# A change to a kernel

A Trainium2 kernel in Tile. Each change is traced through the code before it is run; then its result is given, and at the end why.

## The inputs

From the reference program:

~~~python
D_MODEL = 2048
BATCH = 1
SEQ = 512
DEPTH = 1
CHUNK = 64
QBLOCK = 128
FOX_HEADS = 16
FOX_HEAD_DIM = 64
FOX_WIDTH = FOX_HEADS * FOX_HEAD_DIM
MLA_HEADS = 8
MLA_NOPE_DIM = 128
MLA_ROPE_DIM = 64
MLA_V_DIM = 128
MLA_Q_LORA = 512
MLA_KV_LORA = 256
MLA_QK_DIM = MLA_NOPE_DIM + MLA_ROPE_DIM
MLA_WIDTH = MLA_HEADS * MLA_V_DIM
ROPE_THETA = 10000.0
D_FF = 4 * D_MODEL
LN_EPS = 1e-5
RMS_EPS = 1e-6
N_ADA = 6
IN_SPLITS = (3 * FOX_WIDTH, FOX_HEADS, MLA_Q_LORA, MLA_KV_LORA, MLA_ROPE_DIM, D_MODEL, D_MODEL)
D_IN = sum(IN_SPLITS)
kernel_name = 'hybrid_fox_mla_sqrelu_block'
_drawn_inputs = setup_inputs
def setup_inputs(seed: int = 0) -> dict:
    key = jax.random.key(seed)
    ks = jax.random.split(key, 24)
    beta = (8.0 * DEPTH) ** -0.25
    f32 = jnp.float32
    def nrm(k, shape, fan_in, mult=1.0):
        return jax.random.normal(k, shape, f32) * (fan_in ** -0.5) * mult
    def gain(k, shape):
        return 1.0 + 0.02 * jax.random.normal(k, shape, f32)
    def bias(k, shape):
        return 0.02 * jax.random.normal(k, shape, f32)
    return {
        'x': jax.random.normal(ks[0], (BATCH, SEQ, D_MODEL), f32),
        'c': jax.random.normal(ks[1], (BATCH, D_MODEL), f32),
        'w_ada': nrm(ks[2], (DEPTH, D_MODEL, N_ADA * D_MODEL), D_MODEL),
        'b_ada': bias(ks[3], (DEPTH, N_ADA * D_MODEL)),
        'w_in': nrm(ks[4], (DEPTH, D_MODEL, D_IN), D_MODEL),
        'b_forget': jax.random.uniform(ks[5], (DEPTH, FOX_HEADS), f32, minval=1.0, maxval=5.0),
        'g_q_norm': gain(ks[6], (DEPTH, MLA_Q_LORA)),
        'w_q_up': nrm(ks[7], (DEPTH, MLA_Q_LORA, MLA_HEADS * MLA_QK_DIM), MLA_Q_LORA),
        'g_kv_norm': gain(ks[8], (DEPTH, MLA_KV_LORA)),
        'w_kv_up': nrm(ks[9], (DEPTH, MLA_KV_LORA, MLA_HEADS * (MLA_NOPE_DIM + MLA_V_DIM)), MLA_KV_LORA),
        'w_branch_fox': nrm(ks[10], (DEPTH, FOX_WIDTH, D_MODEL), FOX_WIDTH),
        'w_branch_mla': nrm(ks[11], (DEPTH, MLA_WIDTH, D_MODEL), MLA_WIDTH),
        'w_out': nrm(ks[12], (DEPTH, D_MODEL, D_MODEL), D_MODEL, beta),
        'ln1_g': gain(ks[13], (DEPTH, D_MODEL)),
        'ln1_b': bias(ks[14], (DEPTH, D_MODEL)),
        'w_mlp_up': nrm(ks[15], (DEPTH, D_MODEL, D_FF), D_MODEL),
        'w_mlp_down': nrm(ks[16], (DEPTH, D_FF, D_MODEL), D_FF, beta),
        'ln2_g': gain(ks[17], (DEPTH, D_MODEL)),
        'ln2_b': bias(ks[18], (DEPTH, D_MODEL)),
    }
def setup_inputs(seed=0):
    import zlib
    import numpy as np
    out = dict(_drawn_inputs(seed))
    spreads = {}
    factors = {'g_q_norm': 8.0,
     'w_q_up': 3.512,
     'g_kv_norm': 8.0,
     'ln1_g': 2.758,
     'ln1_b': 2.81,
     'ln2_g': 2.83,
     'ln2_b': 2.843}
    for name, (base, spread) in spreads.items():
        noise = np.random.default_rng([zlib.crc32(name.encode()), seed]).standard_normal(out[name].shape)
        drawn = base * np.exp(spread * noise) if base else spread * noise
        out[name] = __import__('jax').numpy.asarray(drawn.astype(out[name].dtype))
    for name, factor in factors.items():
        out[name] = (out[name] * factor).astype(out[name].dtype)
    return out
~~~

## The kernel

This version passes the check below. Parts that the changes do not touch are left out, as marked.

~~~python
import math
from contextlib import ExitStack
import numpy as np
import concourse.bass as bass
import concourse.tile as tile
from concourse import mybir
from concourse._compat import with_exitstack
F32 = mybir.dt.float32
F32R = mybir.dt.float32r
BF16 = mybir.dt.bfloat16
AF = mybir.ActivationFunctionType
ALU = mybir.AluOpType
AX = mybir.AxisListType
P = 128
S = 512
D = 2048
KT = D // P
NT = S // P
FH = 16
FW = 1024
QL = 512
KVL = 256
RD = 64
MH = 8
DFF = 4 * D
LN_EPS = 1e-5
RMS_EPS = 1e-6
ALPHA = 2.0**0.25
MLA_SCALE = 192.0**-0.5
RB = 3
HB = 4
BIG = 1.0e37
HUGE = 3.0e38
NFB = DFF // 512
OFF_V = 2048
OFF_CQ = 3088
OFF_GA = 3920
OFF_GB = 5968
CONST_F32 = 4 * P + S + S
CONST_BF = 4 * P
def host_constants():
# ... lines 42 to 55 left out
    ).astype(np.float32)
    ang = (pos[:, None] * inv_freq[None, :]).astype(np.float32)
    cos = np.cos(ang).astype(np.float32).T
    sin = np.sin(ang).astype(np.float32).T
# ... lines 60 to 62 left out
    b[:, 0:P] = np.eye(P)
    b[:, P : 2 * P] = np.where(idx[None, :] <= idx[:, None], 0.0, BIG)
    b[:, 2 * P : 3 * P] = np.where(idx[None, :] // 64 <= idx[:, None] // 64, 0.0, BIG)
    b = b[:, : 3 * P]
    return c, b.astype(mybir.dt.np(BF16))
def f(t):
    return t.bitcast(F32)
@with_exitstack
def tile_block(
# ... lines 72 to 81 left out
    g_kv_norm,
    w_kv_up,
    w_branch_fox,
    w_branch_mla,
# ... lines 86 to 95 left out
):
    nc = tc.nc
    PSUM = bass.MemoryType.PSUM
    def pool(name, bufs=1, side="left", space=None):
        st = ExitStack()
        kw = {} if space is None else {"space": space}
        if space is None:
            kw["side"] = side
        p = st.enter_context(tc.tile_pool(name=name, bufs=bufs, reuse_waits="tile", **kw))
        return p, st
    def dram(shape, name):
        return tc.dram_tile(list(shape), F32, name=name)
    gate_d = [dram([P, S], f"gate_d{i}") for i in range(2 * KT)]
    ada_d = [dram([1, 512], f"ada_d{i}") for i in range(8)]
# ... lines 110 to 115 left out
    cc = cp.tile([P, 4 * P], F32, name="cc")
    nc.sync.dma_start(cc, const_f[:, 0 : 4 * P])
    ident = cc[:, 0:P]
    tri = cc[:, P : 2 * P]
    ones = cc[:, 2 * P : 3 * P]
    rotm = cc[:, 3 * P : 4 * P]
    cb = cp.tile([P, 3 * P], BF16, name="cb")
    nc.gpsimd.dma_start(cb, const_b)
    identb = cb[:, 0:P]
    mask_fox = cb[:, P : 2 * P]
    mask_mla = cb[:, 2 * P : 3 * P]
    cols = cp.tile([P, P], F32, name="cols")
    cols2 = cp.tile([P, 8], F32, name="cols2")
    g1c, b1c = cols[:, 96:112], cols[:, 112:128]
    csil = cp.tile([P, KT], F32, name="csil")
    sh2 = cp.tile([P, KT], F32, name="sh2")
    sc2 = cp.tile([P, KT], F32, name="sc2")
    ga2 = cp.tile([P, KT], F32, name="ga2")
    ba2 = cp.tile([P, KT], F32, name="ba2")
    bfb = cp.tile([P, FH], F32, name="bfb")
    b_row = b_ada[0:1, :]
    def bank(name, tag="m", bufs=2, pl=None):
        return (pl or ps).tile([P, 512], F32, name=name, tag=tag, bufs=bufs)
    def gbanks(name, pl=None):
        return [bank(f"{name}_{j}", "g", 6, pl) for j in range(4)]
    def wload(src, nk, ncol, heads=None, out=None):
        raw = wp.tile([P, 1024], F32, name="raw", tag="raw", bufs=RB)
        rv = raw[:, : nk * ncol].rearrange("p (k c) -> p k c", k=nk)
        nc.sync.dma_start(rv, src.rearrange("(k p) c -> p k c", p=P))
        whs, wls = [], []
        for k in range(nk):
            if out is None:
                hi = wp.tile([P, 512], F32R, name="whi", tag="whi", bufs=HB)[:, :ncol]
                lo = wp.tile([P, 512], F32R, name="wlo", tag="wlo", bufs=HB)[:, :ncol]
            else:
                hi, lo = out[k]
            if heads is None:
                parts = [(rv[:, k], hi, lo)]
            else:
                nh, a, b = heads
                s4 = rv[:, k].rearrange("p (h c) -> p h c", h=nh)
                parts = []
                for o0, c0, cw in ((0, 0, a), (nh * a, a, b)):
                    d = [t[:, o0 : o0 + nh * cw].rearrange("p (h c) -> p h c", h=nh) for t in (hi, lo)]
                    parts.append((s4[:, :, c0 : c0 + cw], d[0], d[1]))
            for r_, h_, l_ in parts:
                nc.scalar.copy(h_, r_)
                nc.vector.tensor_sub(l_, r_, f(h_))
            whs.append(hi)
            wls.append(lo)
        return whs, wls
    def mm3(o, ah, al, bh, bl, start, stop):
        nc.tensor.matmul(o, ah, bh, start=start, stop=False)
        nc.tensor.matmul(o, ah, bl, start=False, stop=False)
        nc.tensor.matmul(o, al, bh, start=False, stop=stop)
    def group_fm(w, c0, ncol, acts, kts, name, done, pl=None, cols_=slice(0, S)):
        hold = {}
        def step(i):
            if i == 0:
                hold["b"] = gbanks(name, pl)
            ks = kts[i : i + 2]
            nk = len(ks)
            wh, wl = wload(w[ks[0] * P : (ks[-1] + 1) * P, c0 : c0 + ncol], nk, ncol)
            fin = i + nk == len(kts)
            todo = [(j, kk) for j in range(4) for kk in range(nk)]
            if i + nk < len(kts):
                todo.sort(key=lambda z: z[1])
            for j, kk in todo:
                ah, al = acts[ks[kk]]
                cs = slice(j * P, (j + 1) * P)
                mm3(
                    hold["b"][j][:, cols_], wh[kk][:, cs], wl[kk][:, cs], ah[:, cols_], al[:, cols_],
                    i + kk == 0, fin and kk == nk - 1,
                )
            if fin:
                done(hold["b"])
        return [lambda i=i: step(i) for i in range(0, len(kts), 2)]
    def group_tm(w, c0, ncol, acts, kts, name, done, pl=None, toks=range(NT), spread=1):
        hold = {}
        n = len(kts)
        def step(i):
# ... lines 197 to 199 left out
            ks = kts[i : i + 2]
            nk = len(ks)
            hold["w"].append((i, *wload(w[ks[0] * P : (ks[-1] + 1) * P, c0 : c0 + ncol], nk, ncol)))
            if i // 2 >= n // 2 - spread and i + 2 < n:
                return
            todo = [(b_, ic, kk) for b_ in range(len(toks)) for ic in range(len(hold["w"])) for kk in range(nk)]
            if i + 2 < n:
                todo.sort(key=lambda z: z[1:])
            for b_, ic, kk in todo:
                i0, wh, wl = hold["w"][ic]
                ah, al = acts[kts[i0 + kk] - kts[0]]
                cs = slice(toks[b_] * P, (toks[b_] + 1) * P)
                mm3(
                    hold["b"][b_][:, :ncol], ah[:, cs], al[:, cs], wh[kk], wl[kk],
                    i0 + kk == 0, i0 + kk == n - 1,
                )
            hold["w"] = []
            if i + nk == n:
                done(hold["b"])
        return [lambda i=i: step(i) for i in range(0, n, 2)]
    def merge(*lists, lo=0.0, hi=1.0):
        order = []
        for n, l in enumerate(lists):
            b0, b1 = (lo, hi) if n else (0.0, 1.0)
            order += [(b0 + (i + 0.5) / len(l) * (b1 - b0), n, i) for i in range(len(l))]
        order.sort()
        for _, n, i in order:
            lists[n][i]()
    def rstd(pl, v, n, tag):
        y = pl.tile([P, n], F32, name=f"rs_y_{tag}")
        t = pl.tile([P, n], F32, name=f"rs_t_{tag}")
        nc.scalar.activation(y, v, AF.Sqrt)
        nc.vector.reciprocal(y, y)
        nc.vector.tensor_mul(t, y, y)
        nc.vector.scalar_tensor_tensor(t, t, -0.5, v, ALU.mult, ALU.mult)
        nc.vector.scalar_tensor_tensor(y, t, 1.5, y, ALU.add, ALU.mult)
        return y
    qk_p, st_qk = pool("qk")
    qT = [qk_p.tile([P, S], F32, name=f"qT{i}") for i in range(8)]
    kT = [qk_p.tile([P, S], F32, name=f"kT{i}") for i in range(8)]
    vp, st_v = pool("v")
    v = vp.tile([P, NT, FW], F32, name="v")
    zf = vp.tile([P, NT, FH], F32, name="zf")
    up_, st_u = pool("u", side="right")
    u = [
        (up_.tile([P, S], F32R, name=f"uh{k}"), up_.tile([P, S], F32R, name=f"ul{k}"))
# ... lines 246 to 249 left out
    craw = sp.tile([P, KT], F32, name="craw")
    nc.sync.dma_start(craw, c.rearrange("b (p k) -> (b p) k", p=P))
    rows = sp.tile([P, P], F32, name="rows")
# ... lines 253 to 255 left out
    rows2 = sp.tile([8, P], F32, name="rows2")
# ... lines 257 to 264 left out
    def gemv_steps(cols_at, w, holds, pms=None):
        def step(k0, nk):
            apl = ada_pool["p"]
            rvs = []
            for c0, hold in zip(cols_at, holds):
                if k0 == 0:
                    hold.append(apl.tile([P, 512], F32, name="acc", tag="acc", bufs=3))
                raw = apl.tile([P, 1024], F32, name="araw", tag="araw", bufs=4 if apl is ap_ else 3)
# ... lines 273 to 289 left out
        nk = 1024 // w
        return [lambda k0=k0: step(k0, nk) for k0 in range(0, KT, nk)]
    def gemv_cols(acc, w, n):
        pm = bank(n)
        for j in range(w // P):
            nc.tensor.matmul(
                pm[:, j : j + 1], acc[:, j * P : (j + 1) * P], ones[:, 0:1], start=True, stop=True
            )
        return pm
# ... lines 299 to 301 left out
    def x_step(ka, nk):
        xs = sp.tile([P, NT, 2 * P], F32, name="xs", tag="xs", bufs=2)[:, :, : nk * P]
        nc.sync.dma_start(xs, xv[:, :, ka * P : (ka + nk) * P])
        for kk in range(nk):
            px = bank(f"px{ka + kk}")
            for t in range(NT):
                nc.tensor.transpose(px[:, t * P : (t + 1) * P], xs[:, t, kk * P : (kk + 1) * P], ident)
            xT[ka + kk] = sp.tile([P, S], F32, name=f"xT{ka + kk}", tag="xT", bufs=8)
            nc.scalar.copy(xT[ka + kk], px)
    def mod_steps(bi):
        ka, kb = blocks[bi]
        w = (kb - ka) * P
        nk = kb - ka
# ... lines 315 to 320 left out
        def finish():
            scb = sp.tile([P, 4], F32, name="scb", tag="scb", bufs=2)
            shb = sp.tile([P, 4], F32, name="shb", tag="shb", bufs=2)
            if pms:
                for pm, acc, ofs, dst in ((pms[0], hs[0], KT, scb), (pms[1], hh[0], 0, shb)):
                    for j in range(nk):
                        nc.tensor.matmul(
                            pm[j][:, 0:1], acc[:, j * P : (j + 1) * P], ones[:, 0:1], start=False, stop=True
                        )
                        bc = cols[:, ofs + ka + j : ofs + ka + j + 1]
                        if ofs:
                            nc.vector.scalar_tensor_tensor(
                                dst[:, j : j + 1], pm[j][:, 0:1], 1.0, bc, ALU.add, ALU.add
                            )
                        else:
                            nc.vector.tensor_add(dst[:, j : j + 1], pm[j][:, 0:1], bc)
            else:
                pm = gemv_cols(hs[0], w, f"pms{bi}")
                nc.vector.scalar_tensor_tensor(
                    scb[:, :nk], pm[:, :nk], 1.0, cols[:, KT + ka : KT + kb], ALU.add, ALU.add
                )
                pm = gemv_cols(hh[0], w, f"pmh{bi}")
                nc.vector.tensor_add(shb[:, :nk], pm[:, :nk], cols[:, ka:kb])
            for kt in range(ka, kb):
                j = kt - ka
# ... lines 346 to 348 left out
                nc.vector.tensor_sub(u[kt][1], xT[kt], f(u[kt][0]))
        return steps + [finish]
    def qk_steps(bi):
        ka, kb = blocks[bi]
        steps = []
        for g in range(4):
            def done(banks, g=g):
                scale = -0.125 if g < 2 else 1.0
                for j, dst in enumerate((qT + kT)[4 * g : 4 * g + 4]):
                    if bi == 0:
                        nc.scalar.activation(dst, banks[j], AF.Copy, scale=scale)
                    elif j % 2 == 0:
                        tmp = sp.tile([P, S], F32, name="tmp", tag="tmp", bufs=2)
                        nc.scalar.activation(tmp, banks[j], AF.Copy, scale=scale)
                        nc.gpsimd.tensor_add(dst, dst, tmp)
                    else:
                        nc.vector.scalar_tensor_tensor(dst, banks[j], scale, dst, ALU.mult, ALU.add)
            steps += group_fm(w_in[0], g * 512, 512, u, list(range(ka, kb)), f"qk{bi}_{g}", done)
        return steps
    all_k = list(range(KT))
    v_upto = (0, 1)
    def v_steps(ka, kb):
        steps = []
        for g, (c0, cw) in enumerate(((0, 348), (348, 346), (694, 346))):
            def v_done(banks, g=g, c0=c0, cw=cw):
                c1 = min(c0 + cw, FW)
                for t in range(NT):
                    if ka == 0:
                        nc.scalar.copy(v[:, t, c0:c1], banks[t][:, : c1 - c0])
                    else:
                        nc.vector.tensor_add(v[:, t, c0:c1], banks[t][:, : c1 - c0], v[:, t, c0:c1])
                    if g == 2:
                        nc.vector.tensor_add(
                            zf[:, t, :], banks[t][:, FW - c0 : cw], bfb if ka == 0 else zf[:, t, :]
                        )
            steps += group_tm(
                w_in[0], OFF_V + c0, cw, u[ka:kb], all_k[ka:kb], f"v{ka}_{g}", v_done
            )
        return steps
    steps = mod_steps(0)
    merge(steps[:-1])
    pc = bank("pc")
    nc.tensor.transpose(pc[:, 0:P], rows, ident)
    nc.tensor.transpose(pc[:, P : P + 6], rows2[0:6, :], ident[0:6, 0:6])
    nc.vector.tensor_copy(cols, pc[:, 0:P])
    nc.vector.tensor_copy(cols2[:, 0:6], pc[:, P : P + 6])
    steps[-1]()
    for bi in range(len(blocks)):
        if bi + 1 < len(blocks):
            merge(
                qk_steps(bi) + (v_steps(*blocks[bi]) if bi in v_upto else []),
                mod_steps(bi + 1),
                hi=0.8,
            )
        else:
            merge(qk_steps(bi))
    merge(v_steps(4, KT))
    st_s.close()
    st_a.close()
    lp, st_l = pool("lat")
    cq = [
        (lp.tile([P, S], F32R, name=f"cqh{k}"), lp.tile([P, S], F32R, name=f"cql{k}")) for k in range(4)
    ]
    ckv = [
        (lp.tile([P, S], F32R, name=f"ckh{k}"), lp.tile([P, S], F32R, name=f"ckl{k}")) for k in range(2)
    ]
    krh = lp.tile([P, S], F32R, name="krh")
    krl = lp.tile([P, S], F32R, name="krl")
    rope = lp.tile([P, 2 * S], F32, name="rope")
    nc.gpsimd.dma_start(rope, const_f[:, 4 * P :])
    cosT, sinT = rope[:, 0:S], rope[:, S : 2 * S]
    ncum = lp.tile([P, NT, FH], F32, name="ncum")
    tp, st_t = pool("lat_tmp", side="right")
    at = [tp.tile([P, 896], F32, name=f"at{t}") for t in range(NT)]
    ss = tp.tile([P, 2, NT], F32, name="ss")
    for g in range(2):
        def a_done(banks, g=g):
            for t in range(NT):
                nc.scalar.copy(at[t][:, 416 * g : 416 * (g + 1)], banks[t][:, :416])
        merge(group_tm(w_in[0], OFF_CQ + 416 * g, 416, u, all_k, f"a{g}", a_done))
    e = tp.tile([P, NT, FH], F32, name="e")
    w1 = tp.tile([P, NT, FH], F32, name="w1")
    t1 = tp.tile([P, NT, FH], F32, name="t1")
    l1 = tp.tile([P, NT, FH], F32, name="l1")
# ... lines 433 to 445 left out
    for t in range(NT):
        for j in range(t + 1):
            nc.tensor.matmul(
                pcum[:, t * FH : (t + 1) * FH], tri if j == t else ones, zf[:, j, :],
                start=(j == 0), stop=(j == t),
            )
    cum = tp.tile([P, NT, FH], F32, name="cum")
# ... lines 453 to 455 left out
    for t in range(NT):
        nc.tensor.transpose(pct[0:FH, t * P : (t + 1) * P], cum[:, t, :], ident)
    cumT = tp.tile([FH, S], F32, name="cumT")
    nc.vector.tensor_copy(cumT, pct[0:FH, :])
    nc.gpsimd.dma_start(cum_d, cumT)
    junk = tp.tile([P, 512], F32, name="junk")
    for t in range(NT):
# ... lines 463 to 473 left out
    for k in range(6):
        pt = bank(f"lt{k}")
        for t in range(NT):
            nc.tensor.transpose(pt[:, t * P : (t + 1) * P], at[t][:, k * P : (k + 1) * P], ident)
        dh, dl = cq[k] if k < 4 else ckv[k - 4]
        gcol = cols2[:, k : k + 1]
        nc.scalar.activation(dh, pt, AF.Copy, scale=gcol)
        nc.vector.scalar_tensor_tensor(dl, pt, gcol, f(dh), ALU.mult, ALU.subtract)
    def apply_rope(pl, src, pr, name):
        nc.tensor.matmul(pr, rotm, src, start=True, stop=True)
        t = pl.tile([P, S], F32, name=f"{name}_t", tag="db", bufs=2)
        nc.vector.tensor_mul(t, pr, sinT)
        nc.vector.tensor_mul(src, src, cosT)
        nc.vector.tensor_add(src, src, t)
    pkr = bank("pkr")
    for t in range(NT):
        nc.tensor.transpose(pkr[:, t * P : (t + 1) * P], at[t][:, 768:896], ident)
    kr = tp.tile([P, S], F32, name="kr")
    nc.scalar.copy(kr, pkr)
    apply_rope(tp, kr, bank("pkr2"), "kr")
    nc.scalar.copy(krh, kr)
    nc.vector.tensor_sub(krl, kr, f(krh))
    st_t.close()
    gp, st_g = pool("gates", side="right")
    ada_pool["p"], st_a = pool("ada2", side="right")
    def bg_ada(*which):
        holds = [[] for _ in which]
        def finish():
            for (vi, blk), (acc,) in zip(which, holds):
                n = f"bg{vi}_{blk}"
                if vi in (1, 2):
# ... lines 505 to 507 left out
                    if vi == 1:
                        nc.vector.tensor_add(sh2[:, k0 : k0 + 4], pm[:, 0:4], bc)
                    else:
                        nc.vector.scalar_tensor_tensor(
                            sc2[:, k0 : k0 + 4], pm[:, 0:4], 1.0, bc, ALU.add, ALU.add
                        )
                else:
                    pm = bank(n, pl=psl["p"] or ps)
                    nc.tensor.matmul(pm[0:1, :], ones[:, 0:1], acc, start=True, stop=True)
                    br = ada_pool["p"].tile([1, 512], F32, name="br", tag="br", bufs=1)
                    nc.sync.dma_start(br, b_row[:, (2 + vi) * D + blk * 512 : (2 + vi) * D + (blk + 1) * 512])
                    nc.vector.tensor_add(br, br, pm[0:1, :])
                    nc.gpsimd.dma_start(ada_d[(vi // 3) * 4 + blk], br)
        return gemv_steps([(2 + vi) * D + blk * 512 for vi, blk in which], 512, holds) + [finish]
    gate_steps, bg_steps = [], []
    for g in range(8):
        def g_done(banks, g=g):
            for j in range(4):
                sg = gp.tile([P, S], F32, name="sg", tag="sg", bufs=3)
                nc.scalar.activation(sg, banks[j], AF.Sigmoid)
                nc.gpsimd.dma_start(gate_d[4 * g + j], sg)
        gate_steps += group_fm(w_in[0], OFF_GA + 512 * g, 512, u, all_k, f"g{g}", g_done, ps)
    for vi in (1, 2, 0):
# ... lines 531 to 540 left out
    psa, st_psa = pool("psa", space=PSUM)
    fp, st_f = pool("att", side="right")
    def hilo(shape, name):
        return tuple(fp.tile(shape, F32R, name=f"{name}{n}") for n in "hl")
    qn = [hilo([P, S], f"qn{j}") for j in range(2)]
    kn = [hilo([P, S], f"kn{j}") for j in range(2)]
    vmh, vml = hilo([P, NT, 2, P], "vm")
    qrz = [hilo([P, S], f"qr{j}") for j in range(2)]
    PT_OFF = (0, 512, 896, 1152)
    PTH = [fp.tile([P, 1408], F32R, name=f"pth{i}") for i in range(2)]
    PTL = [fp.tile([P, 1408], F32R, name=f"ptl{i}") for i in range(2)]
    for i in range(2):
        nc.gpsimd.memset(f(PTH[i][:, 1152:1280]), 0.0)
        nc.gpsimd.memset(f(PTL[i][:, 1152:1280]), 0.0)
    qz = [hilo([P, S], f"qz{j}") for j in range(2)]
    for par in range(2):
        for t in qrz[par] + qz[par]:
            nc.gpsimd.memset(f(t[RD * (1 - par) : RD * (2 - par), :]), 0.0)
    PB = 4
    LAG = (1, 3, 6)
    def p_transpose(pt, i, slot, name):
        tr = bank(f"{name}_tr", tag="tr", bufs=2, pl=psa)
        for j in range(i + 1):
            nc.tensor.transpose(tr[:, j * P : (j + 1) * P], pt[:, j * P : (j + 1) * P], ident)
        for j0 in range(0, i + 1, 2):
            if j0 == i:
                sv = tr[:, j0 * P : (j0 + 1) * P]
                dh, dl = (t[slot][:, PT_OFF[j0] : PT_OFF[j0] + P] for t in (PTH, PTL))
            else:
                b0, step = ((i - 1) * P, 3 * P) if j0 == 0 else (PT_OFF[2], 2 * P)
                sv = tr[:, j0 * P : (j0 + 2) * P].rearrange("p (j q) -> p j q", j=2)
                dh, dl = (
                    t[slot][:, b0 : b0 + 2 * step].rearrange("p (j q) -> p j q", j=2)[:, :, P : 2 * P]
                    for t in (PTH, PTL)
                )
            nc.scalar.copy(dh, sv)
            nc.vector.tensor_sub(dl, sv, f(dh))
    def pv(vh, vl, slot, name):
        o = bank(f"{name}_pv", tag="pv", bufs=1, pl=psa)
        for j in range(NT):
            c0 = min(j, 2) * P
            pc_ = slice(PT_OFF[j], PT_OFF[j] + S - c0)
            mm3(o[:, c0:S], vh[:, j, :], vl[:, j, :], PTH[slot][:, pc_], PTL[slot][:, pc_], j == 0, j == NT - 1)
        return o
    def fox_prep(pr):
        kh = fp.tile([P, S], F32R, name=f"kh{pr}", tag="kh", bufs=2)
        kl = fp.tile([P, S], F32R, name=f"kl{pr}", tag="kl", bufs=2)
        nc.scalar.copy(kh, kT[pr])
        nc.vector.tensor_sub(kl, kT[pr], f(kh))
        vh = fp.tile([P, NT, P], F32R, name=f"vh{pr}", tag="vh", bufs=2)
        vl = fp.tile([P, NT, P], F32R, name=f"vl{pr}", tag="vl", bufs=2)
        vs = v[:, :, pr * P : (pr + 1) * P]
        nc.scalar.copy(vh, vs)
        nc.gpsimd.tensor_sub(vl, vs, f(vh))
        return kh, kl, vh, vl
    fox_state = {}
    def fox_units(h):
        pr, par = divmod(h, 2)
        rows_ = slice(RD * par, RD * (par + 1))
        qh, ql = qz[par]
        def prep():
            if par == 0:
                fox_state[pr] = fox_prep(pr)
            nc.scalar.copy(qh[rows_, :], qT[pr][rows_, :])
            nc.vector.tensor_sub(ql[rows_, :], qT[pr][rows_, :], f(qh[rows_, :]))
            ck = fp.tile([P, S], F32, name=f"ck{h}", tag="ck", bufs=2)
            nc.sync.dma_start(ck, cum_d[h : h + 1, :].broadcast_to([P, S]))
            fox_state["ck", h] = ck
        def scores(i):
            kh, kl, _, _ = fox_state[pr]
            ck = fox_state["ck", h]
            n = (i + 1) * P
            nn = max(n, 256)
            nm = f"f{h}_{i}"
            db = fp.tile([P, S], F32, name=f"{nm}_db", tag="db", bufs=2)
            nc.gpsimd.tensor_add(db[:, :n], ck[:, :n], ncum[:, i, h : h + 1].broadcast_to([P, n]))
            sc = bank(f"{nm}_sc", tag="sc", bufs=2, pl=psa)
            qs = slice(i * P, (i + 1) * P)
            mm3(sc[:, :nn], qh[:, qs], ql[:, qs], kh[:, :nn], kl[:, :nn], True, False)
            nc.tensor.matmul(sc[:, qs], identb, mask_fox, start=False, stop=True)
            pt = fp.tile([P, S], F32, name=f"{nm}_p", tag="p", bufs=PB)
            mx = fp.tile([P, 1], F32, name=f"{nm}_mx", tag="mx", bufs=6)
            nc.vector.tensor_tensor_reduce(
                pt[:, :n], sc[:, :n], db[:, :n], 1.0, HUGE, ALU.add, ALU.min, accum_out=mx
            )
            return pt, mx, pt[:, :n]
        def tail(slot):
            _, _, vh, vl = fox_state[pr]
            o = pv(vh, vl, slot, f"f{h}")
            nc.scalar.copy(qT[pr][rows_, :], o[rows_, :])
        return prep, scores, tail, f"f{h}"
    def mla_up(m):
        upb = [bank(f"qu{m}_{j}", tag="up", bufs=3, pl=psa) for j in range(3)]
        for k0 in (0, 2):
            wh, wl = wload(w_q_up[0][k0 * P : (k0 + 2) * P, m * 384 : (m + 1) * 384], 2, 384, (2, P, RD))
            for j in range(3):
                for kk in range(2):
                    ah, al = cq[k0 + kk]
                    cs = slice(j * P, (j + 1) * P)
                    mm3(upb[j], wh[kk][:, cs], wl[kk][:, cs], ah, al, k0 + kk == 0, k0 + kk == 3)
        for j in range(2):
            qh, ql = qn[j]
            nc.scalar.activation(qh, upb[j], AF.Copy, scale=-MLA_SCALE)
            nc.vector.scalar_tensor_tensor(ql, upb[j], -MLA_SCALE, f(qh), ALU.mult, ALU.subtract)
        qr = fp.tile([P, S], F32, name=f"qr{m}", tag="db", bufs=2)
        nc.scalar.activation(qr, upb[2], AF.Copy, scale=-MLA_SCALE)
        apply_rope(fp, qr, bank(f"qrr{m}", tag="up", bufs=3, pl=psa), f"qr{m}")
        for j in range(2):
            rows_ = slice(RD * j, RD * (j + 1))
            nc.scalar.copy(qrz[j][0][rows_, :], qr[rows_, :])
            nc.vector.tensor_sub(qrz[j][1][rows_, :], qr[rows_, :], f(qrz[j][0][rows_, :]))
        wh, wl = wload(w_kv_up[0][:, m * 512 : (m + 1) * 512], 2, 512, (2, P, P))
        for j in range(2):
            o = bank(f"ku{m}_{j}", tag="up", bufs=3, pl=psa)
            for kk in range(2):
                cs = slice(j * P, (j + 1) * P)
                mm3(o, wh[kk][:, cs], wl[kk][:, cs], ckv[kk][0], ckv[kk][1], kk == 0, kk == 1)
            kh, kl = kn[j]
            nc.scalar.copy(kh, o)
            nc.vector.tensor_sub(kl, o, f(kh))
        for t0 in range(0, NT, 2):
            o = bank(f"vu{m}_{t0}", tag="up", bufs=3, pl=psa)
            for t in (t0, t0 + 1):
                ov = o[:, (t - t0) * 256 : (t - t0 + 1) * 256]
                for kk in range(2):
                    ts_ = slice(t * P, (t + 1) * P)
                    mm3(
                        ov, ckv[kk][0][:, ts_], ckv[kk][1][:, ts_], wh[kk][:, 256:512], wl[kk][:, 256:512],
                        kk == 0, kk == 1,
                    )
            dh = vmh[:, t0 : t0 + 2].rearrange("p t h c -> p (t h c)")
            dl = vml[:, t0 : t0 + 2].rearrange("p t h c -> p (t h c)")
            nc.scalar.copy(dh, o)
            nc.vector.tensor_sub(dl, o, f(dh))
    def mla_units(h):
        m, j = divmod(h, 2)
        def prep():
            pass
        def scores(i):
            n = (i + 1) * P
            nn = max(n, 256)
            nm = f"m{h}_{i}"
            sc = bank(f"{nm}_sc", tag="sc", bufs=2, pl=psa)
            qs = slice(i * P, (i + 1) * P)
            mm3(sc[:, :nn], qn[j][0][:, qs], qn[j][1][:, qs], kn[j][0][:, :nn], kn[j][1][:, :nn], True, False)
            mm3(sc[:, :nn], qrz[j][0][:, qs], qrz[j][1][:, qs], krh[:, :nn], krl[:, :nn], False, False)
            nc.tensor.matmul(sc[:, qs], identb, mask_mla, start=False, stop=True)
            pt = fp.tile([P, S], F32, name=f"{nm}_p", tag="p", bufs=PB)
            mx = fp.tile([P, 1], F32, name=f"{nm}_mx", tag="mx", bufs=6)
            nc.vector.tensor_reduce(mx, sc[:, :n], axis=AX.X, op=ALU.min)
            return pt, mx, sc[:, :n]
        def tail(slot):
            o = pv(vmh[:, :, j, :], vml[:, :, j, :], slot, f"m{h}")
            nc.scalar.copy(kT[h], o)
        return prep, scores, tail, f"m{h}"
    order = [("up", 0)]
    for m in range(3):
# ... lines 698 to 701 left out
    step_no = 0
    def advance(force=False):
        nonlocal step_no
        step_no += 1
        while pend and (pend[0][0] <= step_no or force):
            pend.pop(0)[1]()
    def later(lag, fn):
        pend.append((step_no + lag, fn))
        pend.sort(key=lambda z: z[0])
    nh = 0
    for kind, n_ in order:
        if kind == "up":
            mla_up(n_)
            continue
        prep, scores, tail, hn = (fox_units if kind == "f" else mla_units)(n_)
        prep()
        slot = nh % 2
        nh += 1
        for i in range(NT):
            advance()
            pt, mx, src = scores(i)
            n = (i + 1) * P
            rsum = fp.tile([P, 1], F32, name=f"{hn}_{i}_rs", tag="rsum", bufs=6)
            nc.scalar.activation(pt[:, :n], src, AF.Exp, bias=mx, scale=-1.0, accum_out=rsum)
            def norm(pt=pt, rsum=rsum, n=n, nm=f"{hn}_{i}"):
                rinv = fp.tile([P, 1], F32, name=f"{nm}_ri", tag="rinv", bufs=6)
                nc.vector.reciprocal(rinv, rsum)
                nc.vector.tensor_scalar_mul(pt[:, :n], pt[:, :n], rinv)
            later(LAG[0], norm)
            later(LAG[1], lambda pt=pt, i=i, slot=slot, nm=f"{hn}_{i}": p_transpose(pt, i, slot, nm))
        later(LAG[2], lambda tail=tail, slot=slot: tail(slot))
    advance(True)
    st_f.close()
    st_psa.close()
    warm = cp.tile([P, 1], F32, name="warm")
# ... lines 737 to 742 left out
    def y_tiles(n):
        return [tuple(yp.tile([P, S], F32R, name=f"{n}{c_}{k}") for c_ in "hl") for k in range(8)]
    def y_split(dst, src):
        nc.scalar.copy(dst[0], src)
        nc.vector.tensor_sub(dst[1], src, f(dst[0]))
    yf, ym = y_tiles("yf"), y_tiles("ym")
    for k in range(8):
        y_split(yf[k], qT[k])
    y_steps = [lambda k=k: y_split(ym[k], kT[k]) for k in range(8)]
    st_qk.close()
    mp, st_m = pool("merged")
    mg = [
        (mp.tile([P, S], F32R, name=f"mgh{k}"), mp.tile([P, S], F32R, name=f"mgl{k}")) for k in range(KT)
# ... lines 756 to 761 left out
    for g in range(4):
        m1s = []
        def fox_done(banks, g=g, m1s=m1s):
            for j in range(4):
                s1 = bp.tile([P, S], F32, name="s1", tag="s1", bufs=2)
                nc.gpsimd.dma_start(s1, gate_d[4 * g + j])
                m1 = bp.tile([P, S], F32, name="m1", tag="m1", bufs=5)
                nc.vector.tensor_mul(m1, banks[j], s1)
                m1s.append(m1)
        def mla_done(banks, g=g, m1s=m1s):
            for j in range(4):
                s2 = bp.tile([P, S], F32, name="s2", tag="s2", bufs=2)
                nc.gpsimd.dma_start(s2, gate_d[KT + 4 * g + j])
                m2 = bp.tile([P, S], F32, name="m2", tag="m2", bufs=2)
                nc.vector.tensor_mul(m2, banks[j], s2)
                nc.vector.tensor_add(m2, m2, m1s[j])
                mh, ml = mg[4 * g + j]
                nc.scalar.copy(mh, m2)
                nc.vector.tensor_sub(ml, m2, f(mh))
# ... lines 781 to 789 left out
    res = [rp.tile([P, D], F32, name=f"res{t}") for t in range(NT)]
    st1 = [rp.tile([P, 4, 6], F32, name=f"st1_{t}") for t in range(NT)]
# ... lines 792 to 795 left out
    def o_done(banks, g, toks):
        op = opp["p"]
        cs = slice(g * 512, (g + 1) * 512)
        g1b = op.tile([P, 512], F32, name="g1b", tag="g1b", bufs=1)
        nc.sync.dma_start(g1b, ada_d[g].broadcast_to([P, 512]))
        for bk, t in zip(banks, toks):
            tm = op.tile([P, 512], F32, name="tm", tag="tm", bufs=2)
            nc.vector.tensor_mul(tm, bk, g1b)
            nc.vector.scalar_tensor_tensor(res[t][:, cs], res[t][:, cs], ALPHA, tm, ALU.mult, ALU.add)
            nc.vector.bn_stats(st1[t][:, g, :], res[t][:, cs])
    def out_steps(g, toks, spread=1):
        return group_tm(
            w_out[0], g * 512, 512, mg, all_k, f"o{g}_{toks[0]}", lambda b_: o_done(b_, g, toks), ps, toks, spread
        )
    def normalise(t):
        mv = rp.tile([P, 2], F32, name=f"mv1_{t}")
        nc.vector.bn_aggr(mv, st1[t])
        ve = rp.tile([P, 1], F32, name=f"ve1_{t}")
        nc.vector.tensor_scalar_add(ve, mv[:, 1:2], LN_EPS)
        y = rstd(rp, ve, 1, f"n1{t}")
        nc.vector.tensor_scalar(res[t], res[t], mv[:, 0:1], y, ALU.subtract, ALU.mult)
    def u2_steps(half):
        hs_ = slice(half * 256, half * 256 + 256)
        def step(k):
            pt = bank(f"yt{half}_{k}", pl=ps)
            for kk in (k, k + 1):
# ... lines 822 to 826 left out
                tt = opp["p"].tile([P, 256], F32, name="tt", tag="tt", bufs=3)
# ... lines 828 to 840 left out
    u2 = [
        (u2p.tile([P, S], F32R, name=f"u2h{k}"), u2p.tile([P, S], F32R, name=f"u2l{k}")) for k in range(KT)
# ... lines 843 to 849 left out
    def mlp_up(fb, half=None, hs=None):
        hs = [] if hs is None else hs
        ts_ = slice(0, S) if half is None else slice(half * 256, half * 256 + 256)
        def done(banks):
            for j in range(4):
                if len(hs) == j:
                    hs.append([hp.tile([P, S], F32R, name=n, tag=n, bufs=6) for n in ("hh", "hl")])
                hh, hl = hs[j]
                r = hp.tile([P, S], F32, name="r", tag="r", bufs=4)
                nc.scalar.activation(r[:, ts_], banks[j][:, ts_], AF.Relu)
                nc.vector.tensor_mul(r[:, ts_], r[:, ts_], banks[j][:, ts_])
                nc.scalar.copy(hh[:, ts_], r[:, ts_])
                nc.vector.tensor_sub(hl[:, ts_], r[:, ts_], f(hh[:, ts_]))
        return hs, group_fm(w_mlp_up[0], fb * 512, 512, u2, all_k, f"u{fb}_{half}", done, ps, ts_)
    prev, steps = mlp_up(0, 0)
    merge(steps, u2_steps(1), lo=0.1, hi=0.9)
    st_o.close()
    merge(mlp_up(0, 1, prev)[1])
    acc = [hp.tile([P, D], F32, name=f"macc{t}") for t in range(NT)]
    g2b = hp.tile([P, D], F32, name="g2b")
# ... lines 870 to 873 left out
            def done(banks, g=g):
                cs = slice(g * 512, (g + 1) * 512)
                for t in range(NT):
                    ac = acc[t][:, cs]
                    if fb == 0:
                        nc.vector.tensor_copy(ac, banks[t])
                    else:
                        nc.vector.tensor_add(ac, ac, banks[t])
                    if fb == NFB - 2:
                        nc.gpsimd.tensor_mul(ac, ac, g2b[:, cs])
                        nc.gpsimd.tensor_add(res[t][:, cs], res[t][:, cs], ac)
# ... lines 885 to 889 left out
    def residual(cb):
        cs = slice(cb * 512, (cb + 1) * 512)
        g1t = hp.tile([P, 512], F32, name=f"g1t{cb}", tag="r", bufs=4)
        b1t = hp.tile([P, 512], F32, name=f"b1t{cb}", tag="r", bufs=4)
        nc.gpsimd.dma_start(g1t, ln1_g[0:1, cs].broadcast_to([P, 512]))
        nc.gpsimd.dma_start(b1t, ln1_b[0:1, cs].broadcast_to([P, 512]))
        nc.scalar.mul(g1t, g1t, ALPHA)
        nc.scalar.mul(b1t, b1t, ALPHA)
        for t in range(NT):
            nc.vector.tensor_mul(res[t][:, cs], res[t][:, cs], g1t)
            nc.vector.tensor_add(res[t][:, cs], res[t][:, cs], b1t)
# ... lines 901 to 910 left out
    g2t = ep.tile([P, D], F32, name="g2t")
    b2t = ep.tile([P, D], F32, name="b2t")
# ... lines 913 to 916 left out
    for g in range(4):
        for k0 in (0, 2):
            wts[g, k0] = wload(
# ... lines 920 to 922 left out
                else [[lw.tile([P, 512], F32R, name=f"lw{n}{g}_{k0}_{k}") for n in "hl"] for k in range(2)],
            )
    for t in range(NT):
        st = ep.tile([P, 4, 6], F32, name=f"st2_{t}")
# ... lines 927 to 937 left out
        mv = ep.tile([P, 2], F32, name=f"mv2_{t}")
        nc.vector.bn_aggr(mv, st)
        ve = ep.tile([P, 1], F32, name=f"ve2_{t}")
        nc.vector.tensor_scalar_add(ve, mv[:, 1:2], LN_EPS)
        y = rstd(ep, ve, 1, f"n2{t}")
        nm = ep.tile([P, 1], F32, name=f"nm2_{t}")
# ... lines 944 to 958 left out
_INS = [
# ... lines 960 to 962 left out
def kernel(**inputs):
# ... lines 964 to 970 left out
    for name, a in feed:
        arrays[f"in_{name}_dram"] = a
        args.append(
            nc.dram_tensor(f"in_{name}_dram", a.shape, mybir.dt.from_np(a.dtype), kind="ExternalInput").ap()
        )
    args.append(nc.dram_tensor("out_0_dram", (1, S, D), F32, kind="ExternalOutput").ap())
# ... lines 977 to 981 left out
~~~

## The check

Each version is built for the chip and then run in the instruction-level simulator with its race detector on. The run must end, and the outputs must be finite and agree with the reference within bounds. A version can fail by a data race, a semaphore race, a deadlock, NaN or inf, wrong values, a read of memory that it has not written, or a refusal by the build. The simulator fills memory that was never written with NaN and refuses most reads of bytes that still belong to an earlier tile. Tile gives a tile its slot at its first write; tiles of one tag take their slots in the order in which the code first writes them, while other ready work may be reordered; a deadlock over slots is found when the kernel is built.

## Change 1, to the kernel above

~~~diff
--- before.py
+++ after.py
@@ -141,7 +141,16 @@
     def wload(src, nk, ncol, heads=None, out=None):
         raw = wp.tile([P, 1024], F32, name="raw", tag="raw", bufs=RB)
         rv = raw[:, : nk * ncol].rearrange("p (k c) -> p k c", k=nk)
-        nc.sync.dma_start(rv, src.rearrange("(k p) c -> p k c", p=P))
+        sv = src.rearrange("(k p) c -> p k c", p=P)
+        if heads is None:
+            nc.sync.dma_start(rv, sv)
+        else:
+            nh, a, b = heads
+            for k in range(nk):
+                s4 = sv[:, k].rearrange("p (h c) -> p h c", h=nh)
+                for o0, c0, cw in ((0, 0, a), (nh * a, a, b)):
+                    d = rv[:, k, o0 : o0 + nh * cw].rearrange("p (h c) -> p h c", h=nh)
+                    nc.sync.dma_start(d, s4[:, :, c0 : c0 + cw])
         whs, wls = [], []
         for k in range(nk):
             if out is None:
@@ -149,18 +158,8 @@
                 lo = wp.tile([P, 512], F32R, name="wlo", tag="wlo", bufs=HB)[:, :ncol]
             else:
                 hi, lo = out[k]
-            if heads is None:
-                parts = [(rv[:, k], hi, lo)]
-            else:
-                nh, a, b = heads
-                s4 = rv[:, k].rearrange("p (h c) -> p h c", h=nh)
-                parts = []
-                for o0, c0, cw in ((0, 0, a), (nh * a, a, b)):
-                    d = [t[:, o0 : o0 + nh * cw].rearrange("p (h c) -> p h c", h=nh) for t in (hi, lo)]
-                    parts.append((s4[:, :, c0 : c0 + cw], d[0], d[1]))
-            for r_, h_, l_ in parts:
-                nc.scalar.copy(h_, r_)
-                nc.vector.tensor_sub(l_, r_, f(h_))
+            nc.scalar.copy(hi, rv[:, k])
+            nc.vector.tensor_sub(lo, rv[:, k], f(hi))
             whs.append(hi)
             wls.append(lo)
         return whs, wls
@@ -412,8 +411,8 @@
     ckv = [
         (lp.tile([P, S], F32R, name=f"ckh{k}"), lp.tile([P, S], F32R, name=f"ckl{k}")) for k in range(2)
     ]
-    krh = lp.tile([P, S], F32R, name="krh")
-    krl = lp.tile([P, S], F32R, name="krl")
+    HALF = (slice(0, RD), slice(RD, 2 * RD))
+    krp = [lp.tile([P, S], F32R, name=f"krp{j}") for j in range(2)]
     rope = lp.tile([P, 2 * S], F32, name="rope")
     nc.gpsimd.dma_start(rope, const_f[:, 4 * P :])
     cosT, sinT = rope[:, 0:S], rope[:, S : 2 * S]
@@ -491,8 +490,9 @@
     kr = tp.tile([P, S], F32, name="kr")
     nc.scalar.copy(kr, pkr)
     apply_rope(tp, kr, bank("pkr2"), "kr")
-    nc.scalar.copy(krh, kr)
-    nc.vector.tensor_sub(krl, kr, f(krh))
+    for j in range(2):
+        nc.scalar.copy(krp[j][HALF[j], :], kr[HALF[j], :])
+        nc.vector.tensor_sub(krp[1 - j][HALF[j], :], kr[HALF[j], :], f(krp[j][HALF[j], :]))
     st_t.close()
     gp, st_g = pool("gates", side="right")
     ada_pool["p"], st_a = pool("ada2", side="right")
@@ -545,19 +545,16 @@
     qn = [hilo([P, S], f"qn{j}") for j in range(2)]
     kn = [hilo([P, S], f"kn{j}") for j in range(2)]
     vmh, vml = hilo([P, NT, 2, P], "vm")
-    qrz = [hilo([P, S], f"qr{j}") for j in range(2)]
+    qrq = hilo([P, S], "qr")
+    qrl = fp.tile([P, S], F32R, name="qrl")
     PT_OFF = (0, 512, 896, 1152)
     PTH = [fp.tile([P, 1408], F32R, name=f"pth{i}") for i in range(2)]
     PTL = [fp.tile([P, 1408], F32R, name=f"ptl{i}") for i in range(2)]
     for i in range(2):
         nc.gpsimd.memset(f(PTH[i][:, 1152:1280]), 0.0)
         nc.gpsimd.memset(f(PTL[i][:, 1152:1280]), 0.0)
-    qz = [hilo([P, S], f"qz{j}") for j in range(2)]
-    for par in range(2):
-        for t in qrz[par] + qz[par]:
-            nc.gpsimd.memset(f(t[RD * (1 - par) : RD * (2 - par), :]), 0.0)
     PB = 4
-    LAG = (1, 3, 6)
+    LAG = (2, 3, 6)
     def p_transpose(pt, i, slot, name):
         tr = bank(f"{name}_tr", tag="tr", bufs=2, pl=psa)
         for j in range(i + 1):
@@ -583,31 +580,36 @@
             mm3(o[:, c0:S], vh[:, j, :], vl[:, j, :], PTH[slot][:, pc_], PTL[slot][:, pc_], j == 0, j == NT - 1)
         return o
     def fox_prep(pr):
-        kh = fp.tile([P, S], F32R, name=f"kh{pr}", tag="kh", bufs=2)
-        kl = fp.tile([P, S], F32R, name=f"kl{pr}", tag="kl", bufs=2)
-        nc.scalar.copy(kh, kT[pr])
-        nc.vector.tensor_sub(kl, kT[pr], f(kh))
         vh = fp.tile([P, NT, P], F32R, name=f"vh{pr}", tag="vh", bufs=2)
         vl = fp.tile([P, NT, P], F32R, name=f"vl{pr}", tag="vl", bufs=2)
         vs = v[:, :, pr * P : (pr + 1) * P]
         nc.scalar.copy(vh, vs)
         nc.gpsimd.tensor_sub(vl, vs, f(vh))
-        return kh, kl, vh, vl
+        kp, qq = (
+            [fp.tile([P, S], F32R, name=f"{n}{pr}_{par}", tag=f"{n}{par}", bufs=b_) for par in range(2)]
+            for n, b_ in (("kp", 2), ("qq", 1))
+        )
+        ql = fp.tile([P, S], F32R, name=f"ql{pr}", tag="ql", bufs=1)
+        for par in range(2):
+            own, oth = HALF[par], HALF[1 - par]
+            nc.scalar.copy(kp[par][own, :], kT[pr][own, :])
+            nc.vector.tensor_sub(kp[par][oth, :], kT[pr][own, :], f(kp[par][own, :]))
+            nc.scalar.copy(qq[par][own, :], qT[pr][own, :])
+            nc.scalar.copy(qq[par][oth, :], qT[pr][own, :])
+            nc.vector.tensor_sub(ql[own, :], qT[pr][own, :], f(qq[par][own, :]))
+        return kp, qq, ql, vh, vl
     fox_state = {}
     def fox_units(h):
         pr, par = divmod(h, 2)
-        rows_ = slice(RD * par, RD * (par + 1))
-        qh, ql = qz[par]
+        rows_ = HALF[par]
         def prep():
             if par == 0:
                 fox_state[pr] = fox_prep(pr)
-            nc.scalar.copy(qh[rows_, :], qT[pr][rows_, :])
-            nc.vector.tensor_sub(ql[rows_, :], qT[pr][rows_, :], f(qh[rows_, :]))
             ck = fp.tile([P, S], F32, name=f"ck{h}", tag="ck", bufs=2)
             nc.sync.dma_start(ck, cum_d[h : h + 1, :].broadcast_to([P, S]))
             fox_state["ck", h] = ck
         def scores(i):
-            kh, kl, _, _ = fox_state[pr]
+            kp, qq, ql, _, _ = fox_state[pr]
             ck = fox_state["ck", h]
             n = (i + 1) * P
             nn = max(n, 256)
@@ -616,7 +618,8 @@
             nc.gpsimd.tensor_add(db[:, :n], ck[:, :n], ncum[:, i, h : h + 1].broadcast_to([P, n]))
             sc = bank(f"{nm}_sc", tag="sc", bufs=2, pl=psa)
             qs = slice(i * P, (i + 1) * P)
-            mm3(sc[:, :nn], qh[:, qs], ql[:, qs], kh[:, :nn], kl[:, :nn], True, False)
+            nc.tensor.matmul(sc[:, :nn], qq[par][:, qs], kp[par][:, :nn], start=True, stop=False)
+            nc.tensor.matmul(sc[:, :nn], ql[rows_, qs], kp[par][rows_, :nn], start=False, stop=False)
             nc.tensor.matmul(sc[:, qs], identb, mask_fox, start=False, stop=True)
             pt = fp.tile([P, S], F32, name=f"{nm}_p", tag="p", bufs=PB)
             mx = fp.tile([P, 1], F32, name=f"{nm}_mx", tag="mx", bufs=6)
@@ -625,7 +628,7 @@
             )
             return pt, mx, pt[:, :n]
         def tail(slot):
-            _, _, vh, vl = fox_state[pr]
+            _, _, _, vh, vl = fox_state[pr]
             o = pv(vh, vl, slot, f"f{h}")
             nc.scalar.copy(qT[pr][rows_, :], o[rows_, :])
         return prep, scores, tail, f"f{h}"
@@ -646,26 +649,28 @@
         nc.scalar.activation(qr, upb[2], AF.Copy, scale=-MLA_SCALE)
         apply_rope(fp, qr, bank(f"qrr{m}", tag="up", bufs=3, pl=psa), f"qr{m}")
         for j in range(2):
-            rows_ = slice(RD * j, RD * (j + 1))
-            nc.scalar.copy(qrz[j][0][rows_, :], qr[rows_, :])
-            nc.vector.tensor_sub(qrz[j][1][rows_, :], qr[rows_, :], f(qrz[j][0][rows_, :]))
-        wh, wl = wload(w_kv_up[0][:, m * 512 : (m + 1) * 512], 2, 512, (2, P, P))
+            own, oth = HALF[j], HALF[1 - j]
+            nc.scalar.copy(qrq[j][own, :], qr[own, :])
+            nc.scalar.copy(qrq[j][oth, :], qr[own, :])
+            nc.vector.tensor_sub(qrl[own, :], qr[own, :], f(qrq[j][own, :]))
+        wh, wl = wload(w_kv_up[0][:, m * 512 : (m + 1) * 512], 2, 512)
         for j in range(2):
             o = bank(f"ku{m}_{j}", tag="up", bufs=3, pl=psa)
             for kk in range(2):
-                cs = slice(j * P, (j + 1) * P)
+                cs = slice(j * 256, j * 256 + P)
                 mm3(o, wh[kk][:, cs], wl[kk][:, cs], ckv[kk][0], ckv[kk][1], kk == 0, kk == 1)
             kh, kl = kn[j]
             nc.scalar.copy(kh, o)
             nc.vector.tensor_sub(kl, o, f(kh))
+        wv = [[w_.rearrange("p (h c) -> p h c", h=2)[:, :, P : 2 * P] for w_ in l] for l in (wh, wl)]
         for t0 in range(0, NT, 2):
             o = bank(f"vu{m}_{t0}", tag="up", bufs=3, pl=psa)
             for t in (t0, t0 + 1):
-                ov = o[:, (t - t0) * 256 : (t - t0 + 1) * 256]
+                ov = o[:, (t - t0) * 256 : (t - t0 + 1) * 256].rearrange("p (h c) -> p h c", h=2)
                 for kk in range(2):
                     ts_ = slice(t * P, (t + 1) * P)
                     mm3(
-                        ov, ckv[kk][0][:, ts_], ckv[kk][1][:, ts_], wh[kk][:, 256:512], wl[kk][:, 256:512],
+                        ov, ckv[kk][0][:, ts_], ckv[kk][1][:, ts_], wv[0][kk], wv[1][kk],
                         kk == 0, kk == 1,
                     )
             dh = vmh[:, t0 : t0 + 2].rearrange("p t h c -> p (t h c)")
@@ -674,6 +679,7 @@
             nc.vector.tensor_sub(dl, o, f(dh))
     def mla_units(h):
         m, j = divmod(h, 2)
+        rr = HALF[j]
         def prep():
             pass
         def scores(i):
@@ -683,7 +689,8 @@
             sc = bank(f"{nm}_sc", tag="sc", bufs=2, pl=psa)
             qs = slice(i * P, (i + 1) * P)
             mm3(sc[:, :nn], qn[j][0][:, qs], qn[j][1][:, qs], kn[j][0][:, :nn], kn[j][1][:, :nn], True, False)
-            mm3(sc[:, :nn], qrz[j][0][:, qs], qrz[j][1][:, qs], krh[:, :nn], krl[:, :nn], False, False)
+            nc.tensor.matmul(sc[:, :nn], qrq[j][:, qs], krp[j][:, :nn], start=False, stop=False)
+            nc.tensor.matmul(sc[:, :nn], qrl[rr, qs], krp[j][rr, :nn], start=False, stop=False)
             nc.tensor.matmul(sc[:, qs], identb, mask_mla, start=False, stop=True)
             pt = fp.tile([P, S], F32, name=f"{nm}_p", tag="p", bufs=PB)
             mx = fp.tile([P, 1], F32, name=f"{nm}_mx", tag="mx", bufs=6)
~~~

### Trace

1. The hunks in order.
- `wload`, load: with `heads`, the regrouping moves into 2·nk DMAs into `rv` (tag "raw").
- `wload`, split: one copy and one subtract per k over `rv[:, k]`.
- `krh`, `krl` become `krp[0..1]`, same bytes; `HALF` is rows 0:64 and 64:128.
- `krp` is filled by halves from `kr`.
- `qrz` and `qz` (8 tiles) and their memsets go; `qrq` (2) and `qrl` come; `LAG[0]` goes from 1 to 2.
- `fox_prep`: tags "kh", "kl" go; "kp0", "kp1" (bufs 2) and "qq0", "qq1", "ql" (bufs 1) come.
- FoX `prep` loses the q split; `scores` uses a K=128 and a K=64 matmul on bank tag "sc"; `tail` unpacks five values.
- `mla_up`: `qrq`, `qrl` fill; `w_kv_up` loads ungrouped; new `cs`, `wv`, 3-D `ov` on tag "up".
- MLA `scores`: the rope term becomes two matmuls on "sc".

2. `wload` with heads (2, 128, 64), ncol 384, nk 2. `s4` is [128, 2, 192]. Part one writes `rv[:, k, 0:256]` from `s4[:, :, 0:128]`; part two writes 256:384 from `s4[:, :, 128:192]`. All 384 columns are written once, in the old order nope0, nope1, rope0, rope1. The SBUF partition stays in dim 0. Four DMAs now write one tile, and `nc.scalar.copy(hi, rv[:, k])` is a tracked read after them.

3. The kv weights. Columns per head are 128 nope and 128 v. `cs` is 0:128 for j=0 and 256:384 for j=1, both nope. `wv` takes 128:256 and 384:512. `ov` as [128, 2, 128] covers 256 contiguous columns, t=0 at 0:256 and t=1 at 256:512, in the (t h c) order of `dh`. The later step of 256 elements stays inside the 512-element row. The two groups in one bank run one after the other, so the second `start` clears only bits of a finished group.

4. `krp`. For j=0: `krp[0][0:64]` = hi of `kr[0:64]`, `krp[1][0:64]` = lo of it. For j=1: `krp[1][64:128]` = hi, `krp[0][64:128]` = lo of `kr[64:128]`. Each subtract has both inputs and its output on `HALF[j]`. Every row is written before use. The score for head 0 needs `kr[64:128]` to equal `kr[0:64]`. The old code contracted `qrz[1]` (nonzero only on rows 64:128) against `krh`, which is correct only if the key is already duplicated there. The write of `at[t][:, 832:896]` is in lines left out, but the passing result fixes this equality.

5. Score algebra. FoX par=0: `qq[0]` holds q_hi on both halves, `kp[0]` holds k_hi on 0:64 and k_lo on 64:128. The K=128 matmul gives q_hi·k_hi + q_hi·k_lo, and `ql[0:64]`·`kp[0][0:64]` adds q_lo·k_hi: the three terms of `mm3`. For par=1 the halves swap. MLA follows the same pattern with `qrq[j]`, `krp[j]`, `qrl[rr]`; `krp[j][rr]` is the hi part. `start=True` stays on the first matmul only.

6. Operands with shifted partitions. Is `tensor_sub(kp[par][oth, :], kT[pr][own, :], f(kp[par][own, :]))` refused? The Trainium skill, "VectorE: DVE Perf Modes", says the back end compares the start partitions of the SBUF inputs of `tensor_tensor`; both start at `own`, and only the output moves, by 64 partitions with 64 active. The same page's model tracks input and output start quadrants separately, so a differing output is a modelled case, and the hang needs inputs in different quadrants, which no new instruction has. `nc.scalar.copy(qq[par][oth, :], qT[pr][own, :])` shifts likewise; starts are 0 or 64. On ScalarE the Trainium skill does not say. This stays a build risk.

7. The K=64 matmul in the same bank. `matmul(sc[:, :nn], ql[rows_, qs], kp[par][rows_, :nn])` has both operands at partition 0 or 64, a legal row tile. Its TensorE neighbours are the K=128 matmul before and `matmul(sc[:, qs], identb, mask_fox)` after, both on `sc`. The Trainium skill, "PSUM — Partial Sum Buffer", says writes from different row tiles of one tiling mode into one bank collide. Here the neighbours use all 128 rows and overlap the 64-row tile, so they are not disjoint tiles. The K=64 matmuls of rows 0:64 and rows 64:128 belong to different heads, write different `sc` tiles, and have full-array matmuls between them. The stated collision case does not arise.

8. Single-slot tags. "qq0", "qq1", "ql" for pair pr+1 are first written in `fox_prep`, after all `scores` of pair pr are issued, provided both heads of a pair precede the next pair; `order` is partly left out. `scores` is never deferred, so the readers precede the new writes in code. Those readers wait on "sc" slots freed by earlier `tensor_tensor_reduce` or Exp instructions, none of which needs the new tile. No cycle forms. The hoisted read of `qT[pr][64:128]` at par=0 precedes both tails that overwrite `qT[pr]`. `kT[pr]` is still read in `fox_prep`, as before, relative to `nc.scalar.copy(kT[h], o)`.

9. Removed memsets. They zeroed the unused halves of `qz` and `qrz`. Now `kp`, `qq`, `qrq` are written on both halves and `ql`, `qrl` on both over the two trips, before any score. No unwritten row is read, and the only waits removed are those on the memsets.

10. `LAG = (2, 3, 6)`. With steps s counted by `advance`, a tile scored at s is normalised at s+2 and transposed at s+3. First trips: scores at 1, 2; at step 3 norm(1); at step 4 the entries are transpose(1), appended at step 1, and norm(2). Middle: the same shift. Last: the forced drain goes by key, and s+2 precedes s+3 for each tile. Tag "p": at step s the tile of s−3 is transposed before the new one is written, so at most 4 live with `PB = 4`. "rsum" lives two steps of 6 slots. MLA's `sc` is released at the Exp, unaffected. The tail timing against `mla_up` is unchanged.

11. Space in "att", in 2 KiB tiles per partition: removed 4 + 4 + 2 + 2 = 12; added 3 + 4 + 2 + 1 = 10. The pool shrinks by 4 KiB. PSUM is unchanged.

12. Weighing. No certain fault was found: values, coverage, slots and order close in steps 2 to 11. Possible faults rank as a build refusal of the partition-shifted writes or the strided `wv` operand first, then a bank conflict on `sc`. The riskiest new access is `nc.tensor.matmul(sc[:, :nn], ql[rows_, qs], kp[par][rows_, :nn], start=False, stop=False)`, closed by the full-row `nc.tensor.matmul(sc[:, qs], identb, mask_fox, start=False, stop=True)` and the K=128 matmul around it. The version should pass.

Verdict before the run: it passes the check (chance of passing: 66 in 100).

### Result

The version deadlocked.

~~~text
DeadlockException: Deadlock detected!
Tile qrl_6481 (needed by I-6571, InstTensorCopy from kernel.py::653) is waiting for a slot of tag 'qrl' (without tag= or offset=, a tile's tag is its name) of pool 'att' (bufs=1); all of that tag's slots are held by qrl_6482.
Tile qq2_0_7353 (needed by I-7358, InstTensorCopy from kernel.py::597) is waiting for a slot of tag 'qq0' of pool 'att' (bufs=1); all of that tag's slots are held by qq1_0_6997.
Tile kp3_0_7766 (needed by I-7771, InstTensorCopy from kernel.py::595) is waiting for a slot of tag 'kp0' of pool 'att' (bufs=2); all of that tag's slots are held by kp1_0_6995, kp2_0_7351.
Tile qq2_1_7354 (needed by I-7363, InstTensorCopy from kernel.py::597) is waiting for a slot of tag 'qq1' of pool 'att' (bufs=1); all of that tag's slots are held by qq1_1_6998.
Tile kp3_1_7767 (needed by I-7776, InstTensorCopy from kernel.py::595) is waiting for a slot of tag 'kp1' of pool 'att' (bufs=2); all of that tag's slots are held by kp1_1_6996, kp2_1_7352.
Tile ck4_7366 (needed by I-7367, InstDMACopy from kernel.py::609) is waiting for a slot of tag 'ck' of pool 'att' (bufs=2); all of that tag's slots are held by ck2_7010, ck3_7108.
Tile f2_1_db_7056 (needed by I-7057, InstTensorTensor from kernel.py::618) is waiting for a slot of tag 'db' of pool 'att' (bufs=2); all of that tag's slots are held by f2_0_db_7020, qr0_6560.
Tile m1_2_sc_6960 (needed by I-6961, InstMatmult from kernel.py::167) is waiting for a slot of tag 'sc' of pool 'psa' (bufs=2); all of that tag's slots are held by m1_0_sc_6899, m1_1_sc_6936.
Tile whi_8016 (needed by I-8018, InstTensorCopy from kernel.py::161) is waiting for a slot of tag 'whi' (without tag= or offset=, a tile's tag is its name) of pool 'w' (bufs=4); all of that tag's slots are held by whi_7291, whi_7295, whi_7985, whi_7989.
[cut]
~~~

## Trying a fix

The first line says that `qrl_6481` waits for the one slot of tag 'qrl' in pool 'att', held by `qrl_6482`. The change's `qrq = hilo([P, S], "qr")` appends "h" and "l", so `qrq[1]` is named "qrl"; the next line, `qrl = fp.tile([P, S], F32R, name="qrl")`, takes that name again. An untagged tile's tag is its name, so both share bufs=1. In `mla_up`, j=0 first writes the separate `qrl` by `tensor_sub`; j=1 then copies into `qrq[1]`, the `InstTensorCopy` I-6571. But j=1 writes and `scores` reads `qrl` afterwards, so its slot cannot be released. The printed waits on 'qq0', 'kp0', 'ck', 'db', 'sc' and 'whi' likely follow from this; the message is cut. Two slots are needed; renaming the `hilo` pair supplies them. No other printed pair in 'att' repeats a name this way.

~~~diff
--- before.py
+++ after.py
@@ -546,5 +546,5 @@
     kn = [hilo([P, S], f"kn{j}") for j in range(2)]
     vmh, vml = hilo([P, NT, 2, P], "vm")
-    qrq = hilo([P, S], "qr")
+    qrq = hilo([P, S], "qrq")
     qrl = fp.tile([P, S], F32R, name="qrl")
     PT_OFF = (0, 512, 896, 1152)
~~~

The pair becomes "qrqh" and "qrql", so `qrl` keeps its own slot and I-6571 has no slot to wait for. The pool gains 2 KiB per partition over the failing version, yet stays 4 KiB below the kernel before the change, as 10 tiles replace 12. The single-slot FoX tags have finite readers in code order. A hidden fault in the strided `wv` operand or the K=64 matmuls remains the main risk. Chance of passing: 86 in 100.

The patched version passed the check.

The run confirms that separate names for the `hilo` pair and the single tile `qrl` remove the deadlock, and that the rest of the change passes the check; the patched version was not run on a chip. The patch cures the fault for the check. It gives up no overlap and no part of the change, at the cost of one more 2 KiB slot. A distinct name or tag on the single tile `qrl` would serve as well.

## Why change 1 failed

The deciding rule is in the message: without tag= or offset=, a tile's tag is its name. Tiles of one tag are first written in code order, so in `mla_up` the j=0 subtract takes the slot before the j=1 copy asks for it. The last use of `qrl` depends on that copy, so no schedule frees the slot. Before the change the prefixes `f"qr{j}"` gave "qr0h" to "qr1l", all distinct in the pool.

On a chip. The build stops while the instructions are being ordered, so no program exists and nothing reaches a chip.

The trace in hindsight. No step expanded the tile names. Step 1 noted "`qrq` (2) and `qrl` come" and treated them as three separate buffers. Step 8, "Single-slot tags", examined only "qq0", "qq1" and "ql", which have an explicit `tag=`. Its "No cycle forms" was too narrow a basis for step 12's claim that slots close.

Step 11 counted "added 3 + 4 + 2 + 1 = 10". In the failing version `qrq` and `qrl` had 2 slots between them, so the sum was 9 and the pool shrank by 6 KiB, not 4. The count of 10 holds for the patched version.

The failing build did not reach a run, so it left the risks of steps 6 and 12 open. The patched version keeps the partition-shifted writes, the strided `wv` operand and the K=64 matmuls, and it passed, so none of them fails the check.

To carry over. When a change adds an untagged tile or alters the prefix passed to a naming helper, expand every generated name and compare it with the other names and explicit tags in that pool. An untagged tile, one without `tag=` or `offset=`, shares the slots of every tile whose tag equals its name, and the build deadlocks if more of them must be live at once than the tag has slots.
